# A change to a kernel

A Trainium2 kernel in Tile for eight cores. Each change is traced through the code before it is run; then its result is given, and at the end why.

## The inputs

From the reference program:

~~~python
D_MODEL = 2048
BATCH = 1
SEQ = 512
DEPTH = 1
HEAD_DIM = 128
N_HEADS_A = D_MODEL // 256
N_KV_A = max(1, N_HEADS_A // 4)
N_HEADS_B = D_MODEL // 256
GRID_W = 64
NA_ROWS = 8
NA_COLS = 16
Q_BLOCK = 128
ROPE_THETA = 10000.0
ROPE_AXIS_DIM = HEAD_DIM // 2
D_FF = -(-(8 * D_MODEL) // (3 * 256)) * 256
NORM_EPS = 1e-6
IN_SPLITS = (
    N_HEADS_A * HEAD_DIM,
    N_KV_A * HEAD_DIM,
    N_KV_A * HEAD_DIM,
    N_HEADS_B * HEAD_DIM,
    N_HEADS_B * HEAD_DIM,
    N_HEADS_B * HEAD_DIM,
    D_MODEL,
    D_MODEL,
)
D_IN = sum(IN_SPLITS)
kernel_name = "hybrid_gqa_natten_gated_encoder_block"
_drawn_inputs = setup_float32
def setup_float32(seed: int = 0) -> dict:
    key = jax.random.key(0)
    ks = jax.random.split(key, 20)
    f32 = jnp.float32
    D = D_MODEL
    def w(k, shape, fan_in):
        return jax.random.normal(k, shape, f32) * (fan_in ** -0.5)
    def gain(k, shape):
        return 1.0 + 0.05 * jax.random.normal(k, shape, f32)
    return {
        "x": jax.random.normal(ks[0], (BATCH, SEQ, D), f32),
        "c": jax.random.normal(ks[1], (BATCH, D), f32),
        "w_ada": w(ks[2], (DEPTH, D, 6 * D), D) * 0.5,
        "b_ada": 0.02 * jax.random.normal(ks[3], (DEPTH, 6 * D), f32),
        "norm1_w": gain(ks[4], (DEPTH, D)),
        "w_in": w(ks[5], (DEPTH, D, D_IN), D),
        "q_norm_w": gain(ks[6], (DEPTH, HEAD_DIM)),
        "k_norm_w": gain(ks[7], (DEPTH, HEAD_DIM)),
        "nat_rpb": 0.1 * jax.random.normal(ks[8], (DEPTH, N_HEADS_B, 2 * NA_ROWS - 1, 2 * NA_COLS - 1), f32),
        "w_oa": w(ks[9], (DEPTH, N_HEADS_A * HEAD_DIM, D), N_HEADS_A * HEAD_DIM),
        "w_ob": w(ks[10], (DEPTH, N_HEADS_B * HEAD_DIM, D), N_HEADS_B * HEAD_DIM),
        "w_out": w(ks[11], (DEPTH, D, D), D),
        "norm2_w": gain(ks[12], (DEPTH, D)),
        "w_ffn_gate": w(ks[13], (DEPTH, D, D_FF), D),
        "w_ffn_up": w(ks[14], (DEPTH, D, D_FF), D),
        "w_ffn_down": w(ks[15], (DEPTH, D_FF, D), D_FF),
        "final_w": gain(ks[16], (D,)),
    }
def setup_float32(seed=0):
    import zlib
    import numpy as np
    out = dict(_drawn_inputs(seed))
    spreads = {}
    factors = {'b_ada': 3.074,
     'norm1_w': 8.0,
     'q_norm_w': 8.0,
     'k_norm_w': 8.0,
     'nat_rpb': 8.0,
     'norm2_w': 3.782}
    for name, (base, spread) in spreads.items():
        noise = np.random.default_rng([zlib.crc32(name.encode()), seed]).standard_normal(out[name].shape)
        drawn = base * np.exp(spread * noise) if base else spread * noise
        out[name] = __import__('jax').numpy.asarray(drawn.astype(out[name].dtype))
    for name, factor in factors.items():
        out[name] = (out[name] * factor).astype(out[name].dtype)
    return out
def setup_inputs():
    return {k: jnp.asarray(v).astype(jnp.bfloat16) for k, v in setup_float32(0).items()}
~~~

## The kernel

This version passes the check below. Parts that the changes do not touch are left out, as marked.

~~~python
import numpy as np
import ml_dtypes
import concourse.bass as bass
from concourse import mybir
ALL8 = ("core_a", "core_b", "hbm")
BF = mybir.dt.bfloat16
HF = mybir.dt.float16
F32 = mybir.dt.float32
AF = mybir.ActivationFunctionType
OP = mybir.AluOpType
AX = mybir.AxisListType
EPS = 1e-6
NEG = -1e30
def input_shard_spec():
    return {
        "x": (None, None, ALL8),
        "c": (None, ALL8),
        "w_ada": (None, ALL8, None),
        "norm2_w": (None, ALL8),
        "final_w": (ALL8,),
        "nat_rpb": (None, ALL8, None, None),
        "w_oa": (None, None, ALL8),
# ... lines 23 to 56 left out
def kernel(tc, ins, outs):
    nc = tc.nc
    G = [list(range(8))]
# ... lines 60 to 70 left out
    with (
# ... lines 72 to 74 left out
        tc.tile_pool(name="dr", bufs=1, space=bass.MemoryType.DRAM) as dp,
        tc.manual_schedule(engines={mybir.EngineType.PE, mybir.EngineType.SP, mybir.EngineType.DVE, mybir.EngineType.Activation, mybir.EngineType.Pool}),
    ):
        def mm_ps(name):
            return pp.tile([128, 512], F32, name=name, tag="mm", bufs=4)
        def tr_ps(name, dt=BF):
            return pp.tile([128, 1024], dt, name=name, tag="tr", bufs=2)
        def sm_ps(name):
            return pp.tile([128, 512], F32, name=name, tag="sm", bufs=2)
        def group(*dsts, stream=None):
            cm = tc.collective(replica_groups=G, shared_outs=list(dsts), sems=len(dsts), stream=stream)
            return [cm, cm.__enter__(), 0]
        def send(g, dst, src):
            recv = g[1].sems[g[2]]
            g[2] += 1
            inc = g[1].remote_dma_broadcast_einops(dst, src, remote_sem=recv, repeat="R p f -> S p R f")
            g[1].wait_inc(recv, inc, acquire=[dst])
        def done(g):
            g[0].__exit__(None, None, None)
        def after(dma, src):
            tc.add_manual_dep(dma.ins, src.ins.name, mybir.DependencyInfo(mybir.DependencyClass.Sync, mybir.DependencyReason.DATA), reason="queue order")
        def rsqrt_mean(out_ap, in_ap, inv_n):
            first = nc.vector.tensor_scalar(out=in_ap, in0=in_ap, scalar1=inv_n, scalar2=EPS, op0=OP.mult, op1=OP.add)
            nc.gpsimd.tensor_tensor(out=out_ap, in0=in_ap, in1=mhalf[:, 0:in_ap.shape[1]], op=OP.pow)
            return first
        w_gu = big.tile([128, 16, 1408], BF, name="w_gu", offset=0)
        adaG = big.tile([128, 2, 2048], BF, name="adaG", offset=45056)
        adaS = big.tile([128, 2, 2, 2048], BF, name="adaS", offset=61440)
        w_oab = big.tile([128, 2, 8, 256], BF, name="w_oab", offset=77824)
        w_o = big.tile([128, 16, 256], BF, name="w_o", offset=86016)
        wG = big.tile([128, 2, 16, 256], BF, name="wG", offset=94208)
        ada1 = big.tile([128, 2, 4096], BF, name="ada1", offset=110592)
        wA = big.tile([128, 16, 384], BF, name="wA", offset=126976)
        hT = big.tile([128, 2, 8, 512], HF, name="hT", offset=139264)
        xn = big.tile([128, 4, 256], HF, name="xn", offset=155648)
        hs = [big.tile([128, 2, 256], HF, name=f"hs{h}", offset=157696 + 1024 * h) for h in range(2)]
        hq = big.tile([128, 16, 128], HF, name="hq", offset=166912)
        kvall = big.tile([128, 8, 256], HF, name="kvall", offset=171008)
        c_sb = pool.tile([128, 2], BF, name="c_sb")
        brow = pool.tile([114, 128], BF, name="brow")
        cst = pool.tile([128, 1152], BF, name="cst")
        idf = pool.tile([128, 128], F32, name="idf")
        ident16 = pool.tile([128, 128], HF, name="ident16")
        cs = pool.tile([128, 2, 4, 64], F32, name="cs")
        wqk = pool.tile([128, 256], BF, name="wqk")
        fw = pool.tile([128, 256], BF, name="fw")
        xs = pool.tile([128, 4, 256], BF, name="xs")
        mhalf = pool.tile([128, 16], F32, name="mhalf")
        nc.vector.memset(mhalf[:], -0.5)
        dummy = pool.tile([128, 1], F32, name="dummy")
        nc.scalar.activation(out=dummy[:], in_=mhalf[:, 0:1], func=AF.Silu)
        rt = pool.tile([128, 15], BF, name="rt")
# ... lines 127 to 131 left out
        w_ada = ins["w_ada"][0].rearrange("(p a) n -> p a n", p=128)
        def ld_ada(dst, lo, n=2048):
            return nc.sync.dma_start(out=dst, in_=w_ada[:, :, lo:lo + n])
        for b in range(4):
# ... lines 136 to 147 left out
        ssq = pool.tile([128, 4], F32, name="ssq")
        sq_last = []
        for b in range(4):
            junk = pool.tile([128, 256], BF, name=f"junk{b}", tag="junk", bufs=2)
            sq_last.append(nc.vector.scalar_tensor_tensor(out=junk[:], in0=xs[:, b, :], scalar=1.0, in1=xs[:, b, :], op0=OP.mult, op1=OP.mult, accum_out=ssq[:, b:b + 1]))
        cact = pool.tile([128, 2], HF, name="cact")
# ... lines 154 to 160 left out
        ssqa = pool.tile([128, 8, 4], F32, name="ssqa")
        pall = pool.tile([128, 8, 32], F32, name="pall")
        gA = group(ssqa[:], pall[:], hT[:, 0], hT[:, 1], kvall[:])
        send(gA, ssqa[:], ssq[:])
        nc.scalar.activation(out=dummy[:], in_=mhalf[:, 0:1], func=AF.Sigmoid)
        def modpart(ps, w, j0, lo, n):
            for j in range(n):
                for a in range(2):
                    nc.tensor.matmul(ps[:, j0 + j:j0 + j + 1], lhsT=w[:, a, lo + 128 * j:lo + 128 * j + 128], rhs=cact[:, a:a + 1], start=(a == 0), stop=(a == 1))
        def modown(dst, allp, o, j):
            nc.vector.tensor_reduce(out=dst, in_=allp[:, :, bass.ds(pv_ * 2 + o, 2)].rearrange("p r m -> p m r"), axis=AX.X, op=OP.add)
            nc.vector.tensor_tensor(out=dst, in0=dst, in1=bcol[:, bass.ds(pv_ * 2 + 16 * j, 2)], op=OP.add)
        ms = pool.tile([128, 4], F32, name="ms")
        nc.vector.tensor_reduce(out=ms[:], in_=ssqa[:].rearrange("p r b -> p b r"), axis=AX.X, op=OP.add)
        rs1 = pool.tile([128, 4], F32, name="rs1")
        ms_last = rsqrt_mean(rs1[:], ms[:], 1.0 / 2048)
        ps_n = sm_ps("ps_n")
        bcol = pool.tile([128, 114], F32, name="bcol")
# ... lines 179 to 185 left out
        for h in range(2):
            for m in range(2):
                ptx[h, m] = tr_ps(f"pt_x{h}{m}", HF) if h == 0 else pp.tile([128, 1024], HF, name=f"pt_x{h}{m}", tag="mm", bufs=4)
        def xt(h):
            for m in range(2):
                for b in range(2):
                    nc.tensor.transpose(ptx[h, m][:, 128 * b:128 * b + 128], xn[:, 2 * h + b, 128 * m:128 * m + 128], ident16[:])
            nc.vector.tensor_copy(out=hs[h][:, 0, :], in_=ptx[h, 0][:, 0:256])
            return nc.scalar.copy(out=hs[h][:, 1, :], in_=ptx[h, 1][:, 0:256])
        ps_w = pp.tile([128, 512], F32, name="ps_w", tag="mm", bufs=4)
        def warm_up(n):
            for i in range(n):
                nc.tensor.matmul(ps_w[:, 0:256], lhsT=ident16[:], rhs=xn[:, i % 4, :], start=True, stop=True)
# ... lines 199 to 201 left out
        part = pool.tile([128, 32], F32, name="part")
# ... lines 203 to 210 left out
        ash = pool.tile([128, 32], F32, name="ash")
        nc.vector.tensor_reduce(out=ash[:], in_=pall[:].rearrange("p r j -> p j r"), axis=AX.X, op=OP.add)
        nc.vector.tensor_tensor(out=ash[:], in0=ash[:], in1=bcol[:, 0:32], op=OP.add)
        A1 = pool.tile([128, 16], F32, name="A1")
# ... lines 215 to 223 left out
        def ld(dst, col, w, a0=0, a1=16):
            return nc.sync.dma_start(out=dst, in_=w_in[:, a0:a1, bass.ds(col, w)])
# ... lines 226 to 233 left out
        fl = pool.tile([128, 2], F32, name="fl")
# ... lines 235 to 239 left out
        wB = big.tile([128, 16, 384], BF, name="wB", offset=110592)
        ld(wB[:, :, 0:128], pid * 128 + 1536, 128)
        Mt = dp.tile([8, 128, 8], BF, name="Mt")
        for r in range(8):
            nc.sync.dma_start(out=Mt[r], in_=rt[:, 7 - r:15 - r])
        bt = pool.tile([128, 384], BF, name="bt", tag="bt")
        m_ap = Mt[:]
        warm_up(7)
        def h_rhs(h, k):
            return hT[:, h, k // 2, 256 * (k % 2):256 * (k % 2) + 256]
        def h_tok(b, k):
            o = 256 * (k % 2) + 128 * (b % 2)
            return hT[:, b // 2, k // 2, o:o + 128]
        sg = pool.tile([128, 2, 2, 512], BF, name="sg")
        def gate(g, h, kk=((0, 16),)):
            ps = [mm_ps(f"ps_g{g}{h}{m}") for m in range(2)]
            for k0, k1 in kk:
                for m in range(2):
                    for k in range(k0, k1):
                        nc.tensor.matmul(ps[m][:, 0:256], lhsT=wG[:, g, k, 128 * m:128 * m + 128], rhs=h_rhs(h, k), start=(k == 0), stop=(k == 15))
            for m in range(2):
                nc.scalar.activation(out=sg[:, g, m, 256 * h:256 * h + 256], in_=ps[m][:, 0:256], func=AF.Sigmoid)
# ... lines 262 to 271 left out
        csq = pool.tile([128, 2, 64], F32, name="csq")
        nc.vector.tensor_scalar(out=csq[:, 0], in0=cs[:, 0, bass.ds(qv, 1), :].rearrange("p o d -> p (o d)"), scalar1=fl[:, 0:1], scalar2=fl[:, 1:2], op0=OP.mult, op1=OP.add)
        nc.vector.tensor_scalar(out=csq[:, 1], in0=cs[:, 1, bass.ds(qv, 1), :].rearrange("p o d -> p (o d)"), scalar1=fl[:, 0:1], scalar2=None, op0=OP.mult)
        wq = pool.tile([128, 256], F32, name="wq")
        nc.vector.tensor_scalar(out=wq[:, 128:256], in0=wqk[:, 128:256], scalar1=fl[:, 0:1], scalar2=fl[:, 1:2], op0=OP.mult, op1=OP.add)
        nc.vector.tensor_scalar(out=wq[:, 0:128], in0=wqk[:, 0:128], scalar1=128.0 ** -0.5, scalar2=None, op0=OP.mult)
        ps = mm_ps("ps_kv")
        for k in range(16):
            nc.tensor.matmul(ps[:, 0:256], lhsT=hq[:, k, :], rhs=wA[:, k, 128:384], start=(k == 0), stop=(k == 15))
        kvs = pool.tile([128, 2, 64, 2], HF, name="kvs")
        sqk = pool.tile([128, 2], F32, name="sqk")
        for j in range(2):
            jk = pool.tile([128, 256], BF, name=f"jkk{j}", tag="junk", bufs=2)
            nc.scalar.activation(out=jk[:, 0:128], in_=ps[:, 128 * j:128 * j + 128], func=AF.Square, accum_out=sqk[:, j:j + 1])
        rqk = pool.tile([128, 2], F32, name="rqk")
        rsqrt_mean(rqk[:], sqk[:], 1.0 / 128)
        nc.vector.tensor_scalar(out=rqk[:], in0=rqk[:], scalar1=fl[:, 0:1], scalar2=fl[:, 1:2], op0=OP.mult, op1=OP.add)
        kn = big.tile([128, 2, 64, 2], F32, name="kn", offset=160768)
        k0 = big.tile([128, 2, 64, 2], F32, name="k0", offset=161792)
        k1 = big.tile([128, 2, 64, 2], F32, name="k1", offset=162816)
        for j in range(2):
            nc.vector.scalar_tensor_tensor(out=kn[:, j].rearrange("p a t -> p (a t)"), in0=ps[:, 128 * j:128 * j + 128], scalar=rqk[:, j:j + 1],
                                           in1=wq[:, 128:256], op0=OP.mult, op1=OP.mult)
        nc.vector.tensor_tensor(out=k0[:], in0=kn[:], in1=csq[:, 0].unsqueeze(1).unsqueeze(3).to_broadcast([128, 2, 64, 2]), op=OP.mult)
        for e in range(2):
            nc.vector.tensor_tensor(out=k1[:, :, :, e], in0=kn[:, :, :, 1 - e], in1=csq[:, 1].unsqueeze(1).to_broadcast([128, 2, 64]), op=OP.mult)
        for e in range(2):
            kv_last = nc.vector.tensor_tensor(out=kvs[:, :, :, e], in0=k0[:, :, :, e], in1=k1[:, :, :, e], op=(OP.subtract if e == 0 else OP.add))
        gate(1, 1)
        send(gA, kvall[:], kvs[:].rearrange("p j a t -> p (j a t)"))
        done(gA)
        def nr1(ps_ap, name):
            sq = pool.tile([128, 1], F32, name=f"sq{name}", tag="sq", bufs=3)
            jk = pool.tile([128, 256], BF, name=f"jk{name}", tag="junk", bufs=2)
            nc.scalar.activation(out=jk[:, 0:128], in_=ps_ap, func=AF.Square, accum_out=sq[:])
            rq = pool.tile([128, 1], F32, name=f"rq{name}", tag="rq", bufs=3)
            rsqrt_mean(rq[:], sq[:], 1.0 / 128)
            return ps_ap, rq, name
        def nr2(st, w_ap, c_ap, s_ap):
            ps_ap, rq, name = st
            qn = big.tile([128, 64, 2], F32, name=f"qn{name}", tag="qn", bufs=2, offset=163840)
            nc.vector.scalar_tensor_tensor(out=qn[:].rearrange("p a t -> p (a t)"), in0=ps_ap, scalar=rq[:], in1=w_ap, op0=OP.mult, op1=OP.mult)
            t0 = big.tile([128, 64, 2], F32, name=f"t0{name}", tag="t0", bufs=2, offset=164864)
            t1 = big.tile([128, 64, 2], F32, name=f"t1{name}", tag="t1", bufs=2, offset=165888)
            qr = pool.tile([128, 64, 2], HF, name=f"qr{name}", tag="qr", bufs=5)
            nc.vector.tensor_tensor(out=t0[:], in0=qn[:], in1=c_ap.unsqueeze(2).to_broadcast([128, 64, 2]), op=OP.mult)
            for e in range(2):
                nc.vector.tensor_tensor(out=t1[:, :, e], in0=qn[:, :, 1 - e], in1=s_ap, op=OP.mult)
            for e in range(2):
                nc.vector.tensor_tensor(out=qr[:, :, e], in0=t0[:, :, e], in1=t1[:, :, e], op=(OP.subtract if e == 0 else OP.add))
            return qr[:].rearrange("p a t -> p (a t)")
        qT = pool.tile([128, 512], HF, name="qT")
        qr = []
        st = []
        def q2(b):
            qr.append(nr2(st[b], wq[:, 0:128], cs[:, 0, b, :], cs[:, 1, b, :]))
        for b in range(4):
            ps = mm_ps(f"ps_q{b}")
            for k in range(16):
                nc.tensor.matmul(ps[:, 0:128], lhsT=h_tok(b, k), rhs=wA[:, k, 0:128], start=(k == 0), stop=(k == 15))
            st.append(nr1(ps[:, 0:128], f"q{b}"))
            if b:
                q2(b - 1)
        q2(3)
        wg_d = ins["w_ffn_gate"][0].rearrange("(k p) n -> p k n", p=128)
        wu_d = ins["w_ffn_up"][0].rearrange("(k p) n -> p k n", p=128)
        def ld_g(lo, hi, k0=0, k1=16):
            return nc.sync.dma_start(out=w_gu[:, k0:k1, lo:hi], in_=wg_d[:, k0:k1, lo:hi])
        def ld_u(lo, hi, o=768):
            return nc.sync.dma_start(out=w_gu[:, :, o + lo:o + hi], in_=wu_d[:, :, lo:hi])
        after(ld(wB[:, :, 256:384], pid * 128 + 1536 + 2048, 128), kv_last)
        nc.sync.dma_start(out=w_oab[:, 0], in_=ins["w_oa"][0].rearrange("(h p) n -> p h n", p=128))
        c0 = nc.sync.dma_start(out=w_oab[:, 1], in_=ins["w_ob"][0].rearrange("(h p) n -> p h n", p=128))
        c1 = ld_ada(adaS[:, 1], 8192)
        c2 = ld_ada(adaS[:, 0], 6144)
        after(c2, c0)
        c3 = ld_ada(adaG[:], 4096)
        after(c3, c1)
        nc.scalar.activation(out=dummy[:], in_=mhalf[:, 0:1], func=AF.Exp)
        qkB = pool.tile([128, 2, 512], HF, name="qkB")
        vB = pool.tile([128, 4, 128], BF, name="vB")
        def projB(j, h):
            ps = mm_ps(f"ps_b{j}{h}")
            for k in range(16):
                nc.tensor.matmul(ps[:, 0:256], lhsT=wB[:, k, 128 * j:128 * j + 128], rhs=h_rhs(h, k), start=(k == 0), stop=(k == 15))
            nc.scalar.mul(out=qkB[:, j, 256 * h:256 * h + 256], in_=ps[:, 0:256], mul=(128.0 ** -0.5 if j == 0 else 1.0))
        P = {}
        def rowmax(ps, w, name):
            nm = pool.tile([128, 1], F32, name=f"nm{name}", tag="nm", bufs=4)
            nc.vector.tensor_reduce(out=nm[:], in_=ps[:, 0:w], axis=AX.X, op=OP.max, negate=True)
            P[name] = (ps, nm, w)
        def E(name):
            ps, nm, w = P[name]
            pe = big.tile([128, 512], BF, name=f"pe{name}", tag="pe", bufs=4, offset=156672)
            sm = pool.tile([128, 1], F32, name=f"sm{name}", tag="smx", bufs=4)
            nc.scalar.activation(out=pe[:, 0:w], in_=ps[:, 0:w], func=AF.Exp, bias=nm[:], accum_out=sm[:])
            P[name] = (pe, sm, w)
        def N(name):
            pe, sm, w = P[name]
            ri = pool.tile([128, 1], F32, name=f"ri{name}", tag="ri", bufs=4)
            nc.vector.reciprocal(ri[:], sm[:])
            nc.vector.tensor_scalar(out=pe[:, 0:w], in0=pe[:, 0:w], scalar1=ri[:], scalar2=None, op0=OP.mult)
        KB = [(0, 256, 0), (0, 384, 256), (128, 384, 256), (256, 256, 640)]
        KT = {"A": [[0, 1, 2, 3]] * 4, "B": [[0, 1], [0, 1, 2], [1, 2, 3], [2, 3]]}
        kT = pool.tile([128, 4, 128], HF, name="kT")
        vA = pool.tile([128, 4, 128], HF, name="vA")
        def SA(b):
            ps = mm_ps(f"ps_sa{b}")
            nc.tensor.matmul(ps[:], lhsT=qT[:, 128 * b:128 * b + 128], rhs=kT[:].rearrange("p q t -> p (q t)"), start=True, stop=True)
            rowmax(ps, 512, f"A{b}")
        def SB(b):
            k0, w, o = KB[b]
            ps = mm_ps(f"ps_sb{b}")
            nc.tensor.matmul(ps[:, 0:w], lhsT=qkB[:, 0, 128 * b:128 * b + 128], rhs=qkB[:, 1, k0:k0 + w], start=True, stop=False)
            nc.tensor.matmul(ps[:, 0:w], lhsT=permr, rhs=BM[:, o:o + w], start=False, stop=True)
            sbs[b] = (ps, w)
        sbs = {}
        def MB(b):
            rowmax(*sbs[b], f"B{b}")
        PTs, psy = {}, {}
        def TP(hd, b):
            n = len(KT[hd][b])
            pt = tr_ps(f"pt_{hd}{b}")
            for i in range(n):
                nc.tensor.transpose(pt[:, 128 * i:128 * i + 128], P[f"{hd}{b}"][0][:, 128 * i:128 * i + 128], ident)
            PTs[hd, b] = pt
        def C(hd, b):
            n = len(KT[hd][b])
            PT = big.tile([128, 512], BF, name=f"PT{hd}{b}", tag="PT", bufs=3, offset=160768)
            nc.scalar.copy(out=PT[:, 0:128 * n], in_=PTs[hd, b][:, 0:128 * n])
            PTs[hd, b] = PT
        def PVm(hd, b):
            if b == 0:
                psy[hd] = sm_ps(f"ps_y{hd}")
            v = vA if hd == "A" else vB
            kt = KT[hd][b]
            for i, t in enumerate(kt):
                nc.tensor.matmul(psy[hd][:, 128 * b:128 * b + 128], lhsT=v[:, t, :], rhs=PTs[hd, b][:, 128 * i:128 * i + 128],
                                 start=(i == 0), stop=(i == len(kt) - 1))
        ps_v = []
        def VB(b):
            if b == 0:
                ps_v.append(sm_ps("ps_vb"))
            for k in range(16):
                nc.tensor.matmul(ps_v[0][:, 128 * b:128 * b + 128], lhsT=h_tok(b, k), rhs=wB[:, k, 256:384], start=(k == 0), stop=(k == 15))
        def VC(b):
            nc.vector.tensor_copy(out=vB[:, b - 1:b + 1].rearrange("p b d -> p (b d)"), in_=ps_v[0][:, 128 * b - 128:128 * b + 128])
        yA = pool.tile([128, 512], BF, name="yA")
        yB = pool.tile([128, 512], BF, name="yB")
        yAall = big.tile([128, 8, 512], BF, name="yAall", offset=94208)
        yBall = big.tile([128, 8, 512], BF, name="yBall", offset=102400)
        MP = [(0, 128), (128, 256), (256, 512)]
        mall = [big.tile([128, 8, 2 * (t1 - t0)], BF, name=f"mall{t0}", offset=122880 + 32 * t0) for t0, t1 in MP]
        pall2 = pool.tile([128, 8, 48], F32, name="pall2")
# ... lines 426 to 428 left out
        krv = big.tile([128, 4, 128], HF, name="krv", offset=55296)
        nc.vector.tensor_copy(out=krv[:], in_=kvall[:, 0:4, bass.ds(kvv * 128, 128)])
        nc.vector.tensor_copy(out=vA[:], in_=kvall[:, 4:8, bass.ds(kvv * 128, 128)])
        pt = tr_ps("pt_q", HF)
        for b in range(4):
            nc.tensor.transpose(pt[:, 128 * b:128 * b + 128], qr[b], ident16[:])
        nc.vector.tensor_copy(out=qT[:], in_=pt[:, 0:512])
        pt = tr_ps("pt_k", HF)
        for b in range(4):
            nc.tensor.transpose(pt[:, 128 * b:128 * b + 128], krv[:, b, :], ident16[:])
        nc.vector.tensor_copy(out=kT[:].rearrange("p q t -> p (q t)"), in_=pt[:, 0:512])
        projB(1, 0)
        BM = big.tile([128, 896], BF, name="BM", offset=53248)
# ... lines 442 to 450 left out
        N("A1")
        TP("A", 0)
        SA(2)
        SA(3)
        C("A", 0)
        TP("A", 1)
        E("A2")
        C("A", 1)
        E("A3")
        VB(0)
        SB(0)
        SB(1)
        PVm("A", 0)
        PVm("A", 1)
        N("A2")
        N("A3")
        MB(0)
        MB(1)
        TP("A", 2)
        C("A", 2)
        part2 = pool.tile([128, 48], F32, name="part2")
        def mod2(w, o):
            ps = mm_ps(f"ps_mod{o}")
            modpart(ps, w, 0, 0, 16)
            nc.vector.tensor_copy(out=part2[:, o:o + 16], in_=ps[:, 0:16])
        TP("A", 3)
        C("A", 3)
        E("B0")
        E("B1")
        VB(1)
        N("B0")
        VC(1)
        N("B1")
        mod2(adaS[:, 1], 0)
        SB(2)
        SB(3)
        MB(2)
        MB(3)
        PVm("A", 2)
        PVm("A", 3)
        yA_last = nc.scalar.copy(out=yA[:], in_=psy["A"][:])
        send(gB, yAall[:], yA[:])
        after(ld_u(640, 704, 64), yA_last)
        zall = [big.tile([128, 8, 516], BF, name=f"zall{h}", offset=139264 + 8256 * h) for h in range(2)]
        TP("B", 0)
        C("B", 0)
        E("B2")
# ... lines 498 to 500 left out
        N("B3")
        TP("B", 1)
        C("B", 1)
        PVm("B", 0)
        VB(3)
        VC(3)
        TP("B", 2)
        C("B", 2)
        mod2(adaS[:, 0], 16)
        PVm("B", 1)
        TP("B", 3)
        C("B", 3)
        PVm("B", 2)
        PVm("B", 3)
        g12 = pool.tile([128, 512], F32, name="g12")
        yB_last = nc.scalar.copy(out=yB[:], in_=psy["B"][:])
        send(gB, yBall[:], yB[:])
        after(nc.sync.dma_start(out=w_o[:], in_=ins["w_out"][0].rearrange("(k p) n -> p k n", p=128)), yB_last)
        psA = [mm_ps(f"ps_mA{m}") for m in range(2)]
        tA = big.tile([128, 2, 512], BF, name="tA", offset=110592)
        for m in range(2):
            for h in range(2):
                for k in range(8):
                    nc.tensor.matmul(psA[m][:, 256 * h:256 * h + 256], lhsT=w_oab[:, 0, k, 128 * m:128 * m + 128],
                                     rhs=yAall[:, k, 256 * h:256 * h + 256], start=(k == 0), stop=(k == 7))
            nc.vector.tensor_tensor(out=tA[:, m, :], in0=psA[m][:], in1=sg[:, 0, m, :], op=OP.mult)
            if m == 0:
                mod2(adaG, 32)
        m_last = []
        for i, (t0, t1) in enumerate(MP):
            w = t1 - t0
            mT = big.tile([128, 2, w], BF, name=f"mT{i}", offset=112640 + 4 * t0)
            for m in range(2):
                psB = mm_ps(f"ps_mB{i}{m}")
                for k in range(8):
                    nc.tensor.matmul(psB[:, 0:w], lhsT=w_oab[:, 1, k, 128 * m:128 * m + 128], rhs=yBall[:, k, t0:t1], start=(k == 0), stop=(k == 7))
                tB = big.tile([128, 256], BF, name=f"tB{i}{m}", tag="tBb", bufs=2, offset=114688)
                nc.vector.tensor_tensor(out=tB[:, 0:w], in0=psB[:, 0:w], in1=sg[:, 1, m, t0:t1], op=OP.mult)
                ml = nc.vector.tensor_tensor(out=mT[:, m, :], in0=tB[:, 0:w], in1=tA[:, m, t0:t1], op=OP.add)
            m_last.append(ml)
            send(gB, mall[i][:], mT[:].rearrange("p m t -> p (m t)"))
            if i == 0:
                send(gB, pall2[:], part2[:])
        A2 = pool.tile([128, 2], F32, name="A2")
        g1c = pool.tile([128, 2], F32, name="g1c")
        modown(A2[:], pall2, 0, 4)
        nc.vector.scalar_tensor_tensor(out=A2[:], in0=A2[:], scalar=1.0, in1=bcol[:, 112:114], op0=OP.add, op1=OP.mult)
        modown(g1c[:], pall2, 32, 2)
        sh2 = pool.tile([128, 2], F32, name="sh2")
        modown(sh2[:], pall2, 16, 3)
        after(ld_g(0, 256, 0, 8), m_last[2])
        done(gB)
        gZ = group(zall[0][:], zall[1][:], stream="z")
        def g1row():
            psg = sm_ps("ps_g12")
            for m in range(2):
                nc.tensor.matmul(psg[:, 128 * m:128 * m + 128], lhsT=g1c[:, m:m + 1].to_broadcast([128, 128]), rhs=idf[:], start=True, stop=True)
            nc.scalar.copy(out=g12[:, 0:256], in_=psg[:, 0:256])
        x1 = big.tile([128, 4, 256], F32, name="x1", offset=164864)
        zs = [big.tile([128, 2, 258], BF, name=f"zs{h}", offset=168960 + 1056 * h) for h in range(2)]
        pso, x1bs = {}, {}
        z_last = {}
        z_sq = {}
        def O(b, mid=None, at=11):
            ps = mm_ps(f"ps_o{b}")
            h, bb = b // 2, b % 2
            for k in range(16):
                mt = mall[min(b, 2)]
                o = 128 * (k % 2) if b < 2 else 256 * (k % 2) + 128 * bb
                nc.tensor.matmul(ps[:, 0:256], lhsT=mt[:, k // 2, o:o + 128], rhs=w_o[:, k, :], start=(k == 0), stop=(k == 15))
                if k == at and mid is not None:
                    mid()
            tt = pool.tile([128, 256], F32, name=f"tt{b}", tag="tB", bufs=2)
            nc.vector.tensor_tensor(out=tt[:], in0=ps[:, 0:256], in1=g12[:, 0:256], op=OP.mult)
            x1b = big.tile([128, 256], BF, name=f"x1b{b}", tag="x1b", bufs=2, offset=171072)
            nc.vector.tensor_tensor(out=x1b[:], in0=tt[:], in1=xs[:, b, :], op=OP.add)
            jk = pool.tile([128, 256], BF, name=f"jo{b}", tag="junk", bufs=2)
            with nc.allow_low_precision(reason="engine sums in fp32; partial sums travel as bf16"):
                z_sq[b] = nc.scalar.activation(out=jk[:], in_=x1b[:], func=AF.Square, accum_out=zs[h][:, bb, 257:258])
            x1bs[b] = (x1b, tt)
        def ZT(b):
            h, bb = b // 2, b % 2
            pt = tr_ps(f"pt_z{b}")
            for m in range(2):
                nc.tensor.transpose(pt[:, 128 * m:128 * m + 128], x1bs[b][0][:, 128 * m:128 * m + 128], ident)
            for m in range(2):
                z_last[b] = nc.vector.tensor_scalar(out=zs[h][:, m, 128 * bb:128 * bb + 128], in0=pt[:, 128 * m:128 * m + 128], scalar1=A2[:, m:m + 1], scalar2=None, op0=OP.mult)
        def XK(b):
            nc.vector.tensor_tensor(out=x1[:, b, :], in0=x1bs[b][1][:], in1=xs[:, b, :], op=OP.add)
        r2ws = {}
        def RST(h):
            m2 = pool.tile([128, 2], F32, name=f"m2{h}")
            zv = zall[h][:].rearrange("p r (b c) -> p b r c", b=2)[:, :, :, 257]
            nc.vector.tensor_reduce(out=m2[:], in_=zv, axis=AX.X, op=OP.add)
            r2 = pool.tile([128, 2], F32, name=f"r2{h}")
            rsqrt_mean(r2[:], m2[:], 1.0 / 2048)
            r2w = big.tile([128, 2, 128], F32, name=f"r2w{h}", tag="r2w", offset=78336)
            nc.vector.tensor_copy(out=r2w[:], in_=r2[:].unsqueeze(2).to_broadcast([128, 2, 128]))
            r2ws[h] = (r2w, big.tile([128, 256], F32, name=f"rsb{h}", offset=79360 + 1024 * h))
        def RSB(h):
            r2w, rb = r2ws[h]
            ps_r = sm_ps(f"ps_r{h}")
            for bb in range(2):
                nc.tensor.matmul(ps_r[:, 128 * bb:128 * bb + 128], lhsT=r2w[:, bb, :], rhs=idf[:], start=True, stop=True)
            nc.vector.tensor_copy(out=rb[:], in_=ps_r[:, 0:256])
        O(0, g1row)
        O(1, lambda: ZT(0))
        for h in range(2):
            nc.vector.tensor_copy(out=zs[h][:, :, 256], in_=sh2[:])
        def z0():
            ZT(1)
            send(gZ, zall[0][:], zs[0][:].rearrange("p m t -> p (m t)"))
            XK(0)
            XK(1)
        O(2, z0, 8)
        O(3)
        ZT(2)
        XK(2)
        after(ld_g(0, 256, 8, 16), z_last[1])
        ld_u(0, 256)
        ld_g(256, 704)
        ld_u(256, 640)
        nc.sync.dma_start(out=fw[:], in_=ins["final_w"][:].partition_broadcast(128))
        nc.scalar.activation(out=dummy[:], in_=mhalf[:, 0:1], func=AF.Silu)
        bias = pool.tile([128, 11], F32, name="bias")
        hp_last = {}
        def gemm(h, n, ps=None, k0=0, k1=16):
            if ps is None:
                ps = mm_ps(f"ps_f{h}{n}")
            w = 257 if h == 0 else 256
            for k in range(k0, k1):
                o = 258 * (k % 2)
                nc.tensor.matmul(ps[:, 0:w], lhsT=w_gu[:, k, 128 * n:128 * n + 128], rhs=zall[h][:, k // 2, o:o + w], start=(k == 0), stop=(k == 15))
            return ps
        def cbias(h, n, ps):
            if h == 0:
                nc.vector.tensor_copy(out=bias[:, n:n + 1], in_=ps[:, 256:257])
        pend = []
        def tail(h, hp):
            ps_s = sm_ps(f"ps_s{h}")
            ub, sl = pend.pop()
            nc.tensor.matmul(ps_s[:, 0:256], lhsT=mv[:, 0, :], rhs=ub[:], start=True, stop=True)
            nc.tensor.matmul(ps_s[:, 256:512], lhsT=mv[:, 1, :], rhs=sl[:], start=True, stop=True)
            s2 = big.tile([128, 256], F32, name=f"s2{h}", tag="s2", offset=81920)
            nc.scalar.copy(out=s2[:], in_=ps_s[:, 256:512])
            hp_last[h, 2] = nc.vector.tensor_tensor(out=hp[:, 1, :], in0=ps_s[:, 0:256], in1=s2[:], op=OP.mult)
        def gev(h, j, pg):
            rb = r2ws[h][1]
            tg = big.tile([128, 256], F32, name=f"tg{h}{j}", tag="tg", bufs=2, offset=71680)
            cbias(h, j, pg)
            nc.vector.tensor_tensor(out=tg[:], in0=pg[:, 0:256], in1=rb[:], op=OP.mult)
            if j < 5:
                sl = big.tile([128, 256], F32, name=f"sl{h}{j}", tag="sl", bufs=3, offset=82944)
            else:
                sl = big.tile([128, 256], BF, name=f"sb{h}", tag="sb", offset=81408)
            nc.scalar.activation(out=sl[:], in_=tg[:], func=AF.Silu, bias=bias[:, j:j + 1])
            if j == 5:
                ub = big.tile([128, 256], BF, name=f"ub{h}", tag="ub", offset=77824)
                nc.vector.tensor_scalar(out=ub[:], in0=tg[:], scalar1=bias[:, j:j + 1], scalar2=None, op0=OP.add)
                pend.append((ub, sl))
            return sl
        def uev(h, j, pu, sl, hp):
            rb = r2ws[h][1]
            cbias(h, 6 + j, pu)
            tu = big.tile([128, 256], F32, name=f"tu{h}{j}", tag="tu", bufs=2, offset=75776)
            nc.vector.tensor_tensor(out=tu[:], in0=pu[:, 0:256], in1=rb[:], op=OP.mult)
            hp_last[h, j // 2] = nc.vector.scalar_tensor_tensor(out=hp[:, j % 2, :], in0=tu[:], scalar=bias[:, 6 + j:7 + j], in1=sl[:], op0=OP.add, op1=OP.mult)
        def FF(h, j, hp, mid=None):
            pg = gemm(h, j)
            if mid is not None:
                mid()
            if h == 1 and j == 0:
                pu = gemm(h, 6)
                RSB(1)
            sl = gev(h, j, pg)
            if j < 5:
                if j:
                    pu = gemm(h, 6 + j)
                uev(h, j, pu, sl, hp)
        adaG2 = big.tile([128, 2, 2048], BF, name="adaG2", offset=86016)
        Gt = dp.tile([2, 128], F32, name="Gt")
        pall4 = pool.tile([128, 8, 16], F32, name="pall4")
        def g2part():
            ps = sm_ps("ps_g2")
            modpart(ps, adaG2, 0, 0, 16)
            part4 = pool.tile([128, 16], F32, name="part4")
            nc.vector.tensor_copy(out=part4[:], in_=ps[:, 0:16])
            send(gC, pall4[:], part4[:])
        def g2row():
            g2c = pool.tile([128, 2], F32, name="g2c")
            modown(g2c[:], pall4, 0, 5)
            with nc.allow_non_contiguous_dma("small"):
                nc.sync.dma_start(out=Gt[:].rearrange("m p -> p m"), in_=g2c[:])
            g_ap = Gt[:]
            nc.sync.dma_start(out=g12[:, 256:512], in_=bass.AP(tensor=g_ap.tensor, offset=g_ap.offset, ap=[[0, 128], [1, 256]]))
        w_d = big.tile([128, 8, 5, 256], BF, name="w_d", offset=45056)
        w_dt = big.tile([128, 4, 256], BF, name="w_dt", offset=65536)
        mv = big.tile([128, 2, 128], BF, name="mv", offset=67584)
        wd = ins["w_ffn_down"][0].rearrange("(r n) d -> n r d", r=8)
        def zt3():
            ZT(3)
            send(gZ, zall[1][:], zs[1][:].rearrange("p m t -> p (m t)"))
            done(gZ)
            XK(3)
            par = pid % 2
            nc.sync.dma_start(out=mv[:], in_=mv_d[bass.ds(par, 1), :, :, :].rearrange("o p s c -> (o p) s c"))
        def newhp(h, p):
            return big.tile([128, 2, 256], BF, name=f"hp{h}{p}", tag="hp", bufs=2, offset=69632)
        def sendhp(h, p, hp):
            send(gC, hid[h][p][:], hp[:].rearrange("p q t -> p (q t)"))
        def ld_d(j):
            return nc.sync.dma_start(out=w_d[:, :, j, :], in_=wd[128 * j:128 * j + 128])
        hp = newhp(0, 0)
        RST(0)
        pg0 = gemm(0, 0, None, 0, 8)
        pg1 = gemm(0, 1, None, 0, 8)
        zt3()
        gemm(0, 0, pg0, 8)
        hid = [[big.tile([128, 8, 512], BF, name=f"hid{h}{p}", offset=(94208 + 8192 * (3 * h + p) if 3 * h + p < 5 else 156672))
                for p in range(3)] for h in range(2)]
        gC = group(*[hid[h][p][:] for h in range(2) for p in range(3)], pall4[:])
        gemm(0, 1, pg1, 8)
        RSB(0)
        pu0 = gemm(0, 6)
        sl = gev(0, 0, pg0)
        uev(0, 0, pu0, sl, hp)
        sl = gev(0, 1, pg1)
        uev(0, 1, gemm(0, 7), sl, hp)
        sendhp(0, 0, hp)
        after(ld_d(0), hp_last[0, 0])
        ld_d(1)
        hp = newhp(0, 1)
        hp2 = newhp(0, 2)
        sl2 = gev(0, 2, gemm(0, 2))
        sl3 = gev(0, 3, gemm(0, 3))
        sl4 = gev(0, 4, gemm(0, 4))
        uev(0, 2, gemm(0, 8), sl2, hp)
        uev(0, 3, gemm(0, 9), sl3, hp)
        RST(1)
        sendhp(0, 1, hp)
        after(ld_d(2), hp_last[0, 1])
        ld_d(3)
        gev(0, 5, gemm(0, 5))
        pu = gemm(0, 10)
        tail(0, hp2)
        uev(0, 4, pu, sl4, hp2)
        sendhp(0, 2, hp2)
        after(ld_ada(adaG2[:], 10240), hp_last[0, 2])
        ld_d(4)
        wd2 = ins["w_ffn_down"][0].rearrange("(i u n) d -> u n i d", u=2, n=704)
        for u in range(2):
            nc.sync.dma_start(out=w_dt[64 * u:64 * u + 64], in_=wd2[u, 640:704])
        hp = newhp(1, 0)
        FF(1, 0, hp)
        FF(1, 1, hp)
        sendhp(1, 0, hp)
        tsum = [None, None]
        def TS(h):
            tsum[h] = big.tile([128, 4, 256], BF, name=f"tsum{h}", offset=168960 + 2112 * h)
            v = hid[h][2][:].rearrange("p (i u) (j t) -> p i u j t", u=2, j=2)
            nc.vector.tensor_tensor(out=tsum[h][:], in0=v[:, :, 0, 1, :], in1=v[:, :, 1, 1, :], op=OP.add)
        TS(0)
        hp = newhp(1, 1)
        FF(1, 2, hp)
        g2part()
        FF(1, 3, hp)
        sendhp(1, 1, hp)
        g2row()
        hp3 = newhp(1, 2)
        FF(1, 5, hp3)
        FF(1, 4, hp3, lambda: tail(1, hp3))
        sendhp(1, 2, hp3)
        done(gC)
        ov = out[0].rearrange("(r c) d -> c r d", r=8)
        psd = {}
        def D(b, c0=0, c1=256):
            h, bb = b // 2, b % 2
            ps = mm_ps(f"ps_d{b}{c0}")
            n = 0
            for j in range(5):
                for r in range(8):
                    o = 256 * (j % 2) + 128 * bb
                    nc.tensor.matmul(ps[:, 0:c1 - c0], lhsT=hid[h][j // 2][:, r, o:o + 128], rhs=w_d[:, r, j, c0:c1], start=(n == 0), stop=False)
                    n += 1
            for i in range(4):
                nc.tensor.matmul(ps[:, 0:c1 - c0], lhsT=tsum[h][:, i, 128 * bb:128 * bb + 128], rhs=w_dt[:, i, c0:c1], start=False, stop=(i == 3))
            psd[b, c0] = ps
        fsq = pool.tile([128, 4, 2], F32, name="fsq")
        def X(b, c0=0, c1=256, i=0):
            w = c1 - c0
            tt = pool.tile([128, 256], F32, name=f"td{b}{c0}", tag="tB", bufs=2)
            nc.vector.tensor_tensor(out=tt[:, 0:w], in0=psd[b, c0][:, 0:w], in1=g12[:, 256 + c0:256 + c1], op=OP.mult)
            nc.vector.tensor_tensor(out=tt[:, 0:w], in0=tt[:, 0:w], in1=x1[:, b, c0:c1], op=OP.add)
            fx = big.tile([128, 256], BF, name=f"fx{b}{c0}", tag="fx", bufs=3, offset=24832)
            jk = pool.tile([128, 256], BF, name=f"jf{b}{c0}", tag="junk", bufs=2)
            nc.scalar.activation(out=jk[:, 0:w], in_=tt[:, 0:w], func=AF.Square, accum_out=fsq[:, b, i:i + 1])
            fx_last[b, c0] = nc.vector.tensor_tensor(out=fx[:, 0:w], in0=tt[:, 0:w], in1=fw[:, c0:c1], op=OP.mult)
            return fx
        eps_t = pool.tile([128, 1], F32, name="eps_t")
# ... lines 800 to 803 left out
        def FA(b, n=1):
            mf = pool.tile([128, 2], F32, name=f"mf{b}")
            nc.vector.tensor_reduce(out=mf[:, 0:1], in_=fqa[b][:], axis=AX.XY, op=OP.add)
            nc.scalar.activation(out=mf[:, 1:2], in_=mf[:, 0:1], func=AF.Sqrt, scale=1.0 / 2048, bias=eps_t[:])
            rfs[b] = pool.tile([128, 1], F32, name=f"rf{b}")
            nc.vector.reciprocal(rfs[b][:], mf[:, 1:2])
        def FB(b, srcs, dm):
            ot = big.tile([128, 8, 256], BF, name=f"ot{b}", tag="ot", bufs=4, offset=28672)
            for s, lo, hi, r0, r1, eng in srcs:
                src, dst = s[:, r0:r1, :], ot[:, r0:r1, lo:hi]
                if eng == 0:
                    nc.vector.tensor_scalar(out=dst, in0=src, scalar1=rfs[b][:], scalar2=None, op0=OP.mult)
                else:
                    nc.scalar.activation(out=dst, in_=src, func=AF.Copy, scale=rfs[b][:])
            ots[b] = ot
            FD(b, dm)
        ots = {}
        def FD(b, dm):
            ov_b = ov[16 * b:16 * b + 16].rearrange("c r (e d) -> c r e d", e=8)
            return [eng.dma_start(out=ov_b[:, :, lo:hi], in_=ots[b][:, lo:hi]) for eng, lo, hi in dm]
        fas = [big.tile([128, 8, 256], BF, name=f"fa{b}", offset=4096 * b) for b in range(3)]
        fa3t = big.tile([128, 8, 256], BF, name="fa3", offset=12288)
        fa3 = [fa3t[:, :, 0:192], fa3t[:, :, 192:256]]
        fqa = [big.tile([128, 8, 2 if b == 3 else 1], F32, name=f"fqa{b}", offset=16384 + 64 * b) for b in range(4)]
        gD = group(*([f[:] for f in fas] + fa3 + [f[:] for f in fqa]))
        def FS(b):
            return [(fas[b], 0, 256, 0, 6, 0), (fas[b], 0, 256, 6, 8, 1)]
        def send_pair(b, fx):
            send(gD, fqa[b][:], fsq[:, b, 0:1])
            send(gD, fas[b][:], fx[:])
        def send_half(i, fx):
            send(gD, fa3[i], fx[:, 0:192 if i == 0 else 64])
# ... lines 836 to 865 left out
~~~

## The check

Each version is built for the chip and then run in the instruction-level simulator with its race detector on. The run must end, and the outputs must be finite and agree with the reference within bounds. A version can fail by a data race, a semaphore race, a deadlock, NaN or inf, wrong values, a read of memory that it has not written, or a refusal by the build. The simulator fills memory that was never written with NaN and refuses most reads of bytes that still belong to an earlier tile. Tile gives a tile its slot at its first write; tiles of one tag take their slots in the order in which the code first writes them, while other ready work may be reordered; a deadlock over slots is found when the kernel is built. The race detector takes semaphore waits and drains, with what follows from them, as order. Queue order serves between TensorE's matmuls and transposes, except in the row-tile case below; on another engine it does not order a compute instruction's write after an earlier compute instruction's read, whatever the distance. It also counts as data races, when nothing orders them, two engines on one PSUM bank and 32-partition quadrant, reads included; two matmuls from different row tiles of one tiling mode into one bank and quadrant; and two Pool instructions in which different Q7 cores both read or both write the same 16 partitions, the cores being counted from each operand's start partition. A wait on an engine's compute instruction covers its earlier compute instructions. Most reads of SBUF or PSUM bytes last written under another tensor's name are refused, padding included.

## Change 1, to the kernel above

~~~diff
--- before.py
+++ after.py
@@ -337,8 +337,8 @@
         wu_d = ins["w_ffn_up"][0].rearrange("(k p) n -> p k n", p=128)
         def ld_g(lo, hi, k0=0, k1=16):
             return nc.sync.dma_start(out=w_gu[:, k0:k1, lo:hi], in_=wg_d[:, k0:k1, lo:hi])
-        def ld_u(lo, hi, o=768):
-            return nc.sync.dma_start(out=w_gu[:, :, o + lo:o + hi], in_=wu_d[:, :, lo:hi])
+        def ld_u(lo, hi, o=768, k0=0, k1=16):
+            return nc.sync.dma_start(out=w_gu[:, k0:k1, o + lo:o + hi], in_=wu_d[:, k0:k1, lo:hi])
         after(ld(wB[:, :, 256:384], pid * 128 + 1536 + 2048, 128), kv_last)
         nc.sync.dma_start(out=w_oab[:, 0], in_=ins["w_oa"][0].rearrange("(h p) n -> p h n", p=128))
         c0 = nc.sync.dma_start(out=w_oab[:, 1], in_=ins["w_ob"][0].rearrange("(h p) n -> p h n", p=128))
@@ -469,10 +469,14 @@
         TP("A", 2)
         C("A", 2)
         part2 = pool.tile([128, 48], F32, name="part2")
-        def mod2(w, o):
+        def mod2(w, o, between=None):
             ps = mm_ps(f"ps_mod{o}")
-            modpart(ps, w, 0, 0, 16)
+            modpart(ps, w, 0, 0, 8)
+            if between is not None:
+                between()
+            modpart(ps, w, 8, 1024, 8)
             nc.vector.tensor_copy(out=part2[:, o:o + 16], in_=ps[:, 0:16])
+        mod2(adaS[:, 1], 0)
         TP("A", 3)
         C("A", 3)
         E("B0")
@@ -481,7 +485,6 @@
         N("B0")
         VC(1)
         N("B1")
-        mod2(adaS[:, 1], 0)
         SB(2)
         SB(3)
         MB(2)
@@ -491,7 +494,7 @@
         yA_last = nc.scalar.copy(out=yA[:], in_=psy["A"][:])
         send(gB, yAall[:], yA[:])
         after(ld_u(640, 704, 64), yA_last)
-        zall = [big.tile([128, 8, 516], BF, name=f"zall{h}", offset=139264 + 8256 * h) for h in range(2)]
+        zall = [big.tile([128, 2, 8, 260] if h == 0 else [128, 8, 512 + 4], BF, name=f"zall{h}", offset=139264 + 8320 * h) for h in range(2)]
         TP("B", 0)
         C("B", 0)
         E("B2")
@@ -506,10 +509,11 @@
         VC(3)
         TP("B", 2)
         C("B", 2)
-        mod2(adaS[:, 0], 16)
-        PVm("B", 1)
-        TP("B", 3)
-        C("B", 3)
+        def vb1():
+            PVm("B", 1)
+            TP("B", 3)
+            C("B", 3)
+        mod2(adaS[:, 0], 16, vb1)
         PVm("B", 2)
         PVm("B", 3)
         g12 = pool.tile([128, 512], F32, name="g12")
@@ -543,21 +547,25 @@
                 send(gB, pall2[:], part2[:])
         A2 = pool.tile([128, 2], F32, name="A2")
         g1c = pool.tile([128, 2], F32, name="g1c")
+        sh2 = pool.tile([128, 2], F32, name="sh2")
+        modown(g1c[:], pall2, 32, 2)
         modown(A2[:], pall2, 0, 4)
         nc.vector.scalar_tensor_tensor(out=A2[:], in0=A2[:], scalar=1.0, in1=bcol[:, 112:114], op0=OP.add, op1=OP.mult)
-        modown(g1c[:], pall2, 32, 2)
-        sh2 = pool.tile([128, 2], F32, name="sh2")
         modown(sh2[:], pall2, 16, 3)
         after(ld_g(0, 256, 0, 8), m_last[2])
         done(gB)
-        gZ = group(zall[0][:], zall[1][:], stream="z")
+        gZ = group(zall[0][:, 0], zall[0][:, 1], zall[1][:], stream="z")
         def g1row():
             psg = sm_ps("ps_g12")
             for m in range(2):
                 nc.tensor.matmul(psg[:, 128 * m:128 * m + 128], lhsT=g1c[:, m:m + 1].to_broadcast([128, 128]), rhs=idf[:], start=True, stop=True)
             nc.scalar.copy(out=g12[:, 0:256], in_=psg[:, 0:256])
         x1 = big.tile([128, 4, 256], F32, name="x1", offset=164864)
-        zs = [big.tile([128, 2, 258], BF, name=f"zs{h}", offset=168960 + 1056 * h) for h in range(2)]
+        zs = [big.tile([128, 2, 2, 130] if h == 0 else [128, 2, 258], BF, name=f"zs{h}", offset=168960 + 1056 * h) for h in range(2)]
+        for b in range(2):
+            nc.vector.tensor_copy(out=zs[0][:, b, :, 128], in_=sh2[:])
+            nc.vector.memset(zs[0][:, b, 1, 129:130], 0.0)
+        nc.vector.tensor_copy(out=zs[1][:, :, 256], in_=sh2[:])
         pso, x1bs = {}, {}
         z_last = {}
         z_sq = {}
@@ -576,7 +584,7 @@
             nc.vector.tensor_tensor(out=x1b[:], in0=tt[:], in1=xs[:, b, :], op=OP.add)
             jk = pool.tile([128, 256], BF, name=f"jo{b}", tag="junk", bufs=2)
             with nc.allow_low_precision(reason="engine sums in fp32; partial sums travel as bf16"):
-                z_sq[b] = nc.scalar.activation(out=jk[:], in_=x1b[:], func=AF.Square, accum_out=zs[h][:, bb, 257:258])
+                z_sq[b] = nc.scalar.activation(out=jk[:], in_=x1b[:], func=AF.Square, accum_out=zs[0][:, bb, 0, 129:130] if h == 0 else zs[1][:, bb, 257:258])
             x1bs[b] = (x1b, tt)
         def ZT(b):
             h, bb = b // 2, b % 2
@@ -584,13 +592,13 @@
             for m in range(2):
                 nc.tensor.transpose(pt[:, 128 * m:128 * m + 128], x1bs[b][0][:, 128 * m:128 * m + 128], ident)
             for m in range(2):
-                z_last[b] = nc.vector.tensor_scalar(out=zs[h][:, m, 128 * bb:128 * bb + 128], in0=pt[:, 128 * m:128 * m + 128], scalar1=A2[:, m:m + 1], scalar2=None, op0=OP.mult)
+                z_last[b] = nc.vector.tensor_scalar(out=zs[0][:, bb, m, 0:128] if h == 0 else zs[1][:, m, 128 * bb:128 * bb + 128], in0=pt[:, 128 * m:128 * m + 128], scalar1=A2[:, m:m + 1], scalar2=None, op0=OP.mult)
         def XK(b):
             nc.vector.tensor_tensor(out=x1[:, b, :], in0=x1bs[b][1][:], in1=xs[:, b, :], op=OP.add)
         r2ws = {}
         def RST(h):
             m2 = pool.tile([128, 2], F32, name=f"m2{h}")
-            zv = zall[h][:].rearrange("p r (b c) -> p b r c", b=2)[:, :, :, 257]
+            zv = zall[0][:, :, :, 129] if h == 0 else zall[1][:].rearrange("p r (b c) -> p b r c", b=2)[:, :, :, 257]
             nc.vector.tensor_reduce(out=m2[:], in_=zv, axis=AX.X, op=OP.add)
             r2 = pool.tile([128, 2], F32, name=f"r2{h}")
             rsqrt_mean(r2[:], m2[:], 1.0 / 2048)
@@ -604,21 +612,23 @@
                 nc.tensor.matmul(ps_r[:, 128 * bb:128 * bb + 128], lhsT=r2w[:, bb, :], rhs=idf[:], start=True, stop=True)
             nc.vector.tensor_copy(out=rb[:], in_=ps_r[:, 0:256])
         O(0, g1row)
-        O(1, lambda: ZT(0))
-        for h in range(2):
-            nc.vector.tensor_copy(out=zs[h][:, :, 256], in_=sh2[:])
-        def z0():
-            ZT(1)
-            send(gZ, zall[0][:], zs[0][:].rearrange("p m t -> p (m t)"))
+        def z0(b):
+            ZT(b)
+            send(gZ, zall[0][:, b], zs[0][:, b].rearrange("p m t -> p (m t)"))
+        def z01():
+            z0(1)
             XK(0)
             XK(1)
-        O(2, z0, 8)
+        O(1, lambda: z0(0))
+        O(2, z01, 8)
         O(3)
         ZT(2)
         XK(2)
         after(ld_g(0, 256, 8, 16), z_last[1])
-        ld_u(0, 256)
-        ld_g(256, 704)
+        for k0 in (0, 8):
+            ld_u(0, 256, 768, k0, k0 + 8)
+        for k0 in (0, 8):
+            ld_g(256, 704, k0, k0 + 8)
         ld_u(256, 640)
         nc.sync.dma_start(out=fw[:], in_=ins["final_w"][:].partition_broadcast(128))
         nc.scalar.activation(out=dummy[:], in_=mhalf[:, 0:1], func=AF.Silu)
@@ -627,14 +637,19 @@
         def gemm(h, n, ps=None, k0=0, k1=16):
             if ps is None:
                 ps = mm_ps(f"ps_f{h}{n}")
-            w = 257 if h == 0 else 256
+            w = 258 if h == 0 else 256
             for k in range(k0, k1):
-                o = 258 * (k % 2)
-                nc.tensor.matmul(ps[:, 0:w], lhsT=w_gu[:, k, 128 * n:128 * n + 128], rhs=zall[h][:, k // 2, o:o + w], start=(k == 0), stop=(k == 15))
+                if h == 0:
+                    o = 130 * (k % 2)
+                    rhs = zall[0][:, :, k // 2, o:o + 129]
+                else:
+                    o = 258 * (k % 2)
+                    rhs = zall[1][:, k // 2, o:o + 256]
+                nc.tensor.matmul(ps[:, 0:w], lhsT=w_gu[:, k, 128 * n:128 * n + 128], rhs=rhs, start=(k == 0), stop=(k == 15))
             return ps
         def cbias(h, n, ps):
             if h == 0:
-                nc.vector.tensor_copy(out=bias[:, n:n + 1], in_=ps[:, 256:257])
+                nc.vector.tensor_copy(out=bias[:, n:n + 1], in_=ps[:, 128:129])
         pend = []
         def tail(h, hp):
             ps_s = sm_ps(f"ps_s{h}")
@@ -644,11 +659,13 @@
             s2 = big.tile([128, 256], F32, name=f"s2{h}", tag="s2", offset=81920)
             nc.scalar.copy(out=s2[:], in_=ps_s[:, 256:512])
             hp_last[h, 2] = nc.vector.tensor_tensor(out=hp[:, 1, :], in0=ps_s[:, 0:256], in1=s2[:], op=OP.mult)
+        def tv(h, ps):
+            return ps[:, 0:258].rearrange("p (b t) -> p b t", b=2)[:, :, 0:128] if h == 0 else ps[:, 0:256].rearrange("p (b t) -> p b t", b=2)
         def gev(h, j, pg):
             rb = r2ws[h][1]
             tg = big.tile([128, 256], F32, name=f"tg{h}{j}", tag="tg", bufs=2, offset=71680)
             cbias(h, j, pg)
-            nc.vector.tensor_tensor(out=tg[:], in0=pg[:, 0:256], in1=rb[:], op=OP.mult)
+            nc.vector.tensor_tensor(out=tg[:].rearrange("p (b t) -> p b t", b=2), in0=tv(h, pg), in1=rb[:].rearrange("p (b t) -> p b t", b=2), op=OP.mult)
             if j < 5:
                 sl = big.tile([128, 256], F32, name=f"sl{h}{j}", tag="sl", bufs=3, offset=82944)
             else:
@@ -663,7 +680,7 @@
             rb = r2ws[h][1]
             cbias(h, 6 + j, pu)
             tu = big.tile([128, 256], F32, name=f"tu{h}{j}", tag="tu", bufs=2, offset=75776)
-            nc.vector.tensor_tensor(out=tu[:], in0=pu[:, 0:256], in1=rb[:], op=OP.mult)
+            nc.vector.tensor_tensor(out=tu[:].rearrange("p (b t) -> p b t", b=2), in0=tv(h, pu), in1=rb[:].rearrange("p (b t) -> p b t", b=2), op=OP.mult)
             hp_last[h, j // 2] = nc.vector.scalar_tensor_tensor(out=hp[:, j % 2, :], in0=tu[:], scalar=bias[:, 6 + j:7 + j], in1=sl[:], op0=OP.add, op1=OP.mult)
         def FF(h, j, hp, mid=None):
             pg = gemm(h, j)
@@ -721,19 +738,25 @@
         gC = group(*[hid[h][p][:] for h in range(2) for p in range(3)], pall4[:])
         gemm(0, 1, pg1, 8)
         RSB(0)
-        pu0 = gemm(0, 6)
+        def halves(*ns):
+            ps = [gemm(0, n, None, 0, 8) for n in ns]
+            for n, p in zip(ns, ps):
+                yield gemm(0, n, p, 8)
+        g = halves(6, 7)
+        pu0 = next(g)
         sl = gev(0, 0, pg0)
         uev(0, 0, pu0, sl, hp)
         sl = gev(0, 1, pg1)
-        uev(0, 1, gemm(0, 7), sl, hp)
+        uev(0, 1, next(g), sl, hp)
         sendhp(0, 0, hp)
         after(ld_d(0), hp_last[0, 0])
         ld_d(1)
         hp = newhp(0, 1)
         hp2 = newhp(0, 2)
-        sl2 = gev(0, 2, gemm(0, 2))
-        sl3 = gev(0, 3, gemm(0, 3))
-        sl4 = gev(0, 4, gemm(0, 4))
+        g = halves(2, 3, 4)
+        sl2 = gev(0, 2, next(g))
+        sl3 = gev(0, 3, next(g))
+        sl4 = gev(0, 4, next(g))
         uev(0, 2, gemm(0, 8), sl2, hp)
         uev(0, 3, gemm(0, 9), sl3, hp)
         RST(1)
~~~

### Trace

1. The diff, hunk by hunk.
 - `ld_u` gains `k0, k1`; the destination is `w_gu[:, k0:k1, o+lo:o+hi]`.
 - `mod2` splits `modpart` into columns 0..7 and 8..15 with an optional callback. The call `mod2(adaS[:, 1], 0)` moves ahead of `TP("A", 3)`. Touched: an mm bank, `part2`.
 - `zall[0]` becomes `[128, 2, 8, 260]`, and `zall[1]` moves to 139264 + 8320.
 - `vb1` runs `PVm("B",1)`, `TP("B",3)` and `C("B",3)` inside `mod2(adaS[:, 0], 16, vb1)`.
 - The `modown` order becomes g1c, A2, sh2.
 - `gZ` has three shared outs.
 - `zs[0]` becomes `[128, 2, 2, 130]`; its constant columns are written before `O(0)`.
 - `accum_out`, `ZT` and `RST` are re-indexed. There is one send per block b for h = 0.
 - The `ld_u` and `ld_g` loads are split by k.
 - `gemm(0, …)` uses a `[128, 2, 129]` rhs, 258 columns; `cbias` reads column 128; `tv` views PSUM.
 - `halves` interleaves half contractions over mm slots.

2. Addresses. `zall[0]` takes 2·8·260·2 = 8320 bytes, 139264..147584. `zall[1]` takes 8·516·2 = 8256, ending at 155840, where it ended at 155776 before. `mall[2]` ends at 131072 + 8192 = 139264. Above, `pe` and `hid[1][2]` start at 156672. `xn` (155648..157696) is overlapped by 192 bytes instead of 128; its printed readers are `xt` and `warm_up`, long finished. `zs[0]` takes 1040 bytes at 168960, ending at 170000, below `zs[1]` at 170016. If 1040 is rounded up to a multiple of 32 it is 1056, exactly the spacing. `zs[1]` ends at 171048, or 171072 when rounded, where `x1b` starts. No live neighbours collide.

3. Is every byte of `zs[0][:, b]` written before its send? For m = 0, columns 0..127 come from `ZT(b)`, 128 from the `sh2` copy, 129 from `accum_out=zs[0][:, bb, 0, 129:130]`. For m = 1, 0..127 come from `ZT`, 128 from `sh2`, 129 from `nc.vector.memset(zs[0][:, b, 1, 129:130], 0.0)`. All 260 are written under the name `zs0`. `zs[1]` keeps columns 0..255, 256 (copy moved up) and 257 for both m, the latter from blocks 2 and 3.

4. Does the earlier first write of `zs` hit a live tenant? The bytes belonged to `hq` (166912..171008), read by the `ps_kv` matmuls, and to the start of `kvall` (171008), read by the `krv` and `vA` copies. Both groups of readers precede these DVE writes by whole phases, and none depends on a later DVE instruction. `sh2` is filled by `modown(sh2[:], pall2, 16, 3)` just above. Closed.

5. Sends and semaphores. `gZ = group(zall[0][:, 0], zall[0][:, 1], zall[1][:], …)` gives three receive semaphores, and `g[2]` steps 0, 1, 2. The issue order is `z0(0)` in `O(1)`, `z0(1)` in `O(2)`, then `zt3`, so each send matches its dst and has its own semaphore. Shapes: src `[128, 260]`, dst `[128, 8, 260]`. The two dst slices are disjoint halves of one tile, and each is acquired by its own `wait_inc`. `gemm` and `RST(0)` read both halves and therefore depend on both acquires. Every core sends block 0 before block 1, so no cross-core cycle appears.

6. Tag slots around `O`. `tt2` needs `tt0`'s slot, released by `XK(0)`; `x1b2` needs `ZT(0)` and the `XK`/Square readers of the older tiles. `z01` runs at k = 8 of `O(2)`, before `tt2` is written, and `ZT(0)` ran in `O(1)`. In `O(1)` the callback reads `x1bs[0]`, set at the end of `O(0)`.

7. `mod2` columns: the second part uses j0 = 8, lo = 1024, so j = 0 gives column 8 from weights 1024, as 128·8 did, and j = 7 gives column 15 from 1920..2047. Could a start in one column spoil another in the bank? Each column's two-matmul sum finishes before the next start, and a start clears bits, not data, as the Trainium skill's PSUM page says. `vb1` writes only sm and tr banks, so `ps_mod16` is undisturbed.

8. Does the moved `mod2(adaS[:, 1], 0)` deadlock? The mm sequence stays sa0, sa1, b11, sa2, sa3, sb0, sb1, mod0, sb2, sb3, because `TP`, `C` and `VB` use other tags. mod0 can take sa2's slot after `E("A2")`, issued earlier on ACT. Its weights come from `c1`, which has no `after` and sits early on SP. The `part2` copy on DVE waits only for those matmuls and follows `MB(0)`, `MB(1)`, so `E("B0")` is not held by it. No cycle.

9. `vb1`: `TP("B",3)` needs `N("B3")`, already issued, and a tr slot freed by `C("B",1)`. `C("B",3)` needs the fourth PT slot, released by `PVm("B",0)`, earlier on PE. `PVm("B",3)` still follows `C("B",3)`. Closed by that order.

10. `gemm` indices. For k = 0, o = 0, r = 0: rhs is columns 0..128 of both blocks. For k = 9, r = 4, o = 130: columns 130..258. For k = 15, r = 7. Feature 256r + 128m + p equals 128k + p, matching `w_gu[:, k]`. PSUM columns are 0..127 block 0, 128 shift, 129..256 block 1, 257 shift again. `cbias` reads 128; `tv` reads 0..127 and 129..256. 258 fp32 values are 1032 bytes, within one 2 KiB bank.

11. Are the operands legal? The rhs keeps partitions in dim 0 with free steps 2080 and 1, bf16, so every address is element aligned. The DVE multiply has one PSUM input and matching `[128, 2, 128]` views for h = 0 and h = 1. The matmul output is written as `ps[:, 0:258]` against a `[128, 2, 129]` rhs: element counts agree, 258 each. No printed line demands equal ranks, and the Trainium skill does not say; this remains a small doubt.

12. `RST(0)`: `zall[0][:, :, :, 129]` is `[128, 2, 8]`, the m = 0 slot of each core. Reducing X gives per-token sums for blocks 0 and 1, as before; the zero in the m = 1 slot is not read.

13. `halves(6, 7)`: pg0, pg1, f06 and f07 occupy the four mm slots, following ps_o0..ps_o3, whose DVE readers were issued earlier. Each open group has its own bank, with start only at k = 0 and stop at k = 15. `halves(2, 3, 4)` reuses pg0 (freed by `gev(0,0)`), pg1 (`gev(0,1)`) and f06 (`uev(0,0)`); then `gemm(0, 8)` takes f07's after `uev(0,1)`. All four evacuations precede on DVE and need nothing from the new tiles. `sl` creation order is unchanged. No slot cycle.

14. Split loads: `ld_u(0, 256, 768, k0, k0+8)` for 0 and 8 covers k = 0..15, columns 768..1023; `ld_g(256, 704, …)` likewise. Does the loop name `k0` clobber the rope tile `k0`? Its last printed reader is the `kvs` loop, and `SB`, `gate` and `gemm` bind their own. `g` as a generator is likewise shadow-free.

15. Weighing: addresses, written bytes, semaphore order, slots and indices all close. The riskiest new access is the strided `zall[0][:, :, k // 2, o:o + 129]` read with its 258-column output, closed by `tv` and `cbias` using the same 129 stride and by the two acquires. The remaining doubt is a builder shape check. The forecast is that the version runs to the end with agreeing outputs.

Verdict before the run: it passes the check (chance of passing: 86 in 100).

### Result

The version passed the check.

## Why change 1 passed

A near version read memory that it had not written, or went out of bounds:

~~~text
concourse.bass_interp.WorkerFailure: Worker process crashed during simulation: 2 (exit code 1), 3 (exit code 1), 4 (exit code 1), 5 (exit code 1), 6 (exit code 1), 7 (exit code 1), 8 (exit code 1)
Worker 2 raised RuntimeError: Attempt to read data for sbuf tensor zs0_1268 (id: 161) accessed memory that's potentially conflicting with
- hq_119 (line 111, id: 18)
(The other workers' errors are in this exception's `raised`, and on stderr.)
~~~

From that version to this one:

~~~diff
--- before.py
+++ after.py
@@ -565,4 +565,5 @@
         for b in range(2):
             nc.vector.tensor_copy(out=zs[0][:, b, :, 128], in_=sh2[:])
+            nc.vector.memset(zs[0][:, b, 1, 129:130], 0.0)
         nc.vector.tensor_copy(out=zs[1][:, :, 256], in_=sh2[:])
         pso, x1bs = {}, {}
~~~

The weak point is the re-laid `zs[0]`, shape `[128, 2, 2, 130]`. Each `zs[0][:, b]` is sent whole, 260 elements per partition. `ZT(b)` writes columns 0 to 127 for both m, the `sh2` copy writes column 128, and `accum_out=zs[0][:, bb, 0, 129:130]` writes column 129 for m = 0 only. Column 129 for m = 1 carries no value that `RST(0)` or `gemm` reads, yet `send(gZ, zall[0][:, b], …)` reads it. The only writer is `nc.vector.memset(zs[0][:, b, 1, 129:130], 0.0)`.

The near version differs by exactly that line. The missing elements lie at bytes 169478 (b = 0) and 169998 (b = 1), inside `hq` (166912 to 171008). The message says a read of `zs0_1268` hit memory "potentially conflicting with" `hq_119`. The reading instruction is not named, but the two sends of `zs[0]` are its only printed readers. A broadcast with `repeat=` is a push, so each core reads its own source; the first such read is the send of block 0. The deciding rule comes from the check, as the message shows: most reads of bytes last written under another tile's name are refused, padding included. The old layout had no hole, because column 257 of each m was filled by one of the two blocks.

On a chip. No chip run of this version is shown, and a pass in the simulator leaves that open.

The trace in hindsight. The forecast was right, and step 3 decided it: it counts all 260 elements and quotes the memset that the near version lacked. Step 6 is false in "the `XK`/Square readers of the older tiles": `XK` reads `x1bs[b][1]`, which is `tt`; the readers of `x1b` are the Square and the `ZT` transposes. Its slot conclusion stands. Step 9 is false in "the fourth PT slot": `bufs=3`, so `C("B", 3)` reuses the slot of `PT` B0, which `PVm("B", 0)` releases. Step 8 counts sa0, sa1 and b11, whose calls are left out; the printed order from `SA(2)` on suffices for mod0. The result settles the shape doubt of step 11.

To carry over. When a send buffer is re-laid so that one column carries data in only one of its rows, count the writers of every element that the whole-slice send reads, unused padding included.
